# A change to a kernel

A Trainium2 kernel in raw Bass. Each change is traced through the code before it is run; then its result is given, and at the end why.

## The inputs

From the reference program:

~~~python
D_MODEL = 1024
BATCH = 1
SEQ = 128
DEPTH = 2
DEC_BATCH = 1
DEC_SEQ = 128
PAST_LEN = 128
GRID_W = 64
ROPE_THETA = 10000.0
NORM_EPS = 1e-6
Q_BLOCK = 128
RET_HEADS = 4
RET_QK_DIM = 64
RET_V_DIM = 64
RET_CHUNK = 128
DIFF_HEADS = 4
DIFF_QK_DIM = 32
DIFF_V_DIM = 2 * DIFF_QK_DIM
MLA_HEADS = 8
MLA_Q_LORA = 256
MLA_KV_LORA = 128
MLA_NOPE_DIM = 64
MLA_ROPE_DIM = 32
MLA_V_DIM = 64
RET_QK_W = RET_HEADS * RET_QK_DIM
RET_V_W = RET_HEADS * RET_V_DIM
DIFF_QK_W = DIFF_HEADS * 2 * DIFF_QK_DIM
DIFF_V_W = DIFF_HEADS * DIFF_V_DIM
MLA_V_W = MLA_HEADS * MLA_V_DIM
MIX_W = RET_V_W + DIFF_V_W + MLA_V_W
IN_SPLITS = (RET_QK_W, RET_QK_W, RET_V_W, RET_V_W, DIFF_QK_W, DIFF_QK_W, DIFF_V_W, MLA_Q_LORA, MLA_KV_LORA, MLA_ROPE_DIM)
IN_W = sum(IN_SPLITS)
N_EXPERTS = 64
TOP_K = 6
N_GROUPS = 8
TOPK_GROUPS = 4
EXPERT_FF = 256
SHARED_FF = 256
ROUTED_SCALE = 2.5
EXPERT_BLOCK = 128
kernel_name = 'hybrid_ret_diff_mla_moe_dit_step'
~~~

The reference program's inputs, by name, type and shape:

~~~text
x_prompt: float32 [1, 128, 1024]
x_sample: float32 [1, 128, 1024]
cache_diff_k: float32 [1, 2, 4, 128, 64]
cache_diff_v: float32 [1, 2, 4, 128, 64]
cache_mla_ckv: float32 [1, 2, 128, 128]
cache_mla_kpe: float32 [1, 2, 128, 32]
state_ret_fwd: float32 [1, 2, 4, 64, 64]
state_ret_bwd: float32 [1, 2, 4, 64, 64]
c: float32 [1, 1024]
c_ctx: float32 [1024]
w_ada: float32 [2, 1024, 6144]
b_ada: float32 [2, 6144]
norm_mix: float32 [2, 1024]
norm_ffn: float32 [2, 1024]
norm_final: float32 [1024]
w_in: float32 [2, 1024, 2208]
ret_decay_fwd: float32 [2, 4]
ret_decay_bwd: float32 [2, 4]
diff_lambda: float32 [2, 4, 32]
diff_subln: float32 [2, 64]
mla_q_norm: float32 [2, 256]
mla_w_uq: float32 [2, 256, 768]
mla_kv_norm: float32 [2, 128]
mla_w_ukv: float32 [2, 128, 1024]
w_out: float32 [2, 1024, 1024]
router_w: float32 [2, 1024, 64]
router_bias: float32 [2, 64]
exp_w_gate: float32 [2, 64, 1024, 256]
exp_w_up: float32 [2, 64, 1024, 256]
exp_w_down: float32 [2, 64, 256, 1024]
sh_w_gate: float32 [2, 1024, 256]
sh_w_up: float32 [2, 1024, 256]
sh_w_down: float32 [2, 256, 1024]
~~~

## The kernel

This version passes the check below. Parts that the changes do not touch are left out, as marked.

~~~python
import math
from contextlib import ExitStack
import numpy as np
import concourse.bass as bass
from concourse import mybir
F32 = mybir.dt.float32
BF16 = mybir.dt.bfloat16
I32 = mybir.dt.int32
U32 = mybir.dt.uint32
ALU = mybir.AluOpType
ACT = mybir.ActivationFunctionType
AX = mybir.AxisListType
P = 128
D = 1024
NC_ = D // P
G = 2
T = G * P
DEPTH = 2
# ... lines 19 to 21 left out
RET_H, RET_D = 4, 64
DIF_H, DIF_D, DIF_V = 4, 32, 64
MLA_H, MLA_N, MLA_R, MLA_V = 8, 64, 32, 64
MLA_QK = MLA_N + MLA_R
Q_LORA, KV_LORA = 256, 128
# ... lines 27 to 32 left out
FIXED = 4
TURNS = 10
QUAD_CAP, PAIR_CAP = 32, 64
ROUNDS = 2 + 2 * TURNS
PER_TURN = 6
UP_TURN, DOWN_TURN = 1, 2
ARENA = 18816
TAKEN, NEVER = 3.0e38, -3.0e38
def quad_at(m):
    return FIXED + PER_TURN * m
def pair_at(m):
    return FIXED + PER_TURN * m + 4
# ... lines 45 to 50 left out
def shape_constants():
# ... lines 52 to 82 left out
    first = np.maximum(FIXED - i, 0) * 1e6 + (P - i)
# ... lines 84 to 123 left out
def trunk(nc, t, out):
    ctx = ExitStack()
    with ctx:
# ... lines 127 to 130 left out
        RING = 4
# ... lines 132 to 134 left out
        xT = sb("xT", [P, NC_, T])
        xh = sb("xh", [P, 2, NC_, T])
        xn, hT = xh[:, 0], xh[:, 1]
        at = CO["order"] + P
# ... lines 139 to 158 left out
        small = sb("small", [P, 512])
        arena = sb("arena", [P, ARENA])
        flag_i = sb("flag_i", [1, DEPTH], I32)
        order_i = sb("order_i", [1, DEPTH, E], I32)
        at = [0]
# ... lines 164 to 167 left out
        def split(ap, *sizes):
            o, parts = 0, []
            for n in sizes:
                parts.append(ap[:, o:o + n])
                o += n
            return parts
# ... lines 174 to 196 left out
        a_q, a_k, a_s = split(dn[:, 1].rearrange("p j n -> p (j n)"), 2 * T, 2 * T, 8 * P)
# ... lines 198 to 200 left out
        a_v, a_x, a_kd, a_dm = split(dn[:, 2].rearrange("p j n -> p (j n)"), G * 256, 4 * P, 2 * 256, 4 * P)
# ... lines 202 to 205 left out
        prob = xn.rearrange("p c t -> p (c t)").rearrange("p (b n) -> p b n", b=2)
        mixT = xn
        at[0] = 0
        h_tok = carve(G * D).rearrange("p (g c t) -> p g c t", g=G, c=NC_)
        final_gain = carve(D)
# ... lines 211 to 215 left out
        yy = carve(D).rearrange("p (c t) -> p c t", c=NC_)
# ... lines 217 to 224 left out
        top8 = carve(G * 8).rearrange("p (g a) -> p g a", g=G)
        gleft = carve(G * 8).rearrange("p (g a) -> p g a", g=G)
        eleft = carve(G * E).rearrange("p (g e) -> p g e", g=G)
        hit = carve(1024)
        posu = carve(G * E).rearrange("p (g e) -> p g e", g=G)
# ... lines 230 to 235 stand in the diff
        turned_in = hit[0:E, 512:1024].rearrange("p (a t) -> p a t", a=4)
        pos = carve(G * E).rearrange("p (e g) -> p e g", g=G)
        wgt = carve(G * E).rearrange("p (e g) -> p e g", g=G)
        over_gated = carve(G * P).rearrange("p (g s) -> p g s", g=G)
# ... lines 240 to 244 left out
        fifth_dn = carve(2 * D).rearrange("p (j n) -> p j n", j=2)
        fourth_dn = carve(2 * D).rearrange("p (j n) -> p j n", j=2)
        PS = ctx.enter_context(nc.psum_tensor("PS", [P, 8, 512], F32))
        def C(name, w=P, parts=P):
            return cst[0:parts, CO[name]:CO[name] + w]
        def col(name, w=1):
            o = CO["cols"] + COL[name]
            return cst[:, o:o + w]
# ... lines 253 to 270 left out
        names = """const_in x_in small_in gain_in router_in router_done weights_used store_done
# ... lines 272 to 279 left out
            ret_s sT_ready ret_x cross_ready t_k ktok_ready d_rot d_roped uq qm_ready
            ret_o ret_sum ret_std ret_mixed kv_p kv_ready kpe_rot kpe_roped q_rot q_roped
            ukv_k km_a km_rows ukv_v vm_ready
            s_half s_ready nb_ready exp_done p_scaled dt_turned dt_out pt_turned pt_even pt_odd pv_done o_done dif_sum dif_std dif_normed
            t_mix mixT_a mixT_d wo_done x_bank
# ... lines 285 to 291 stand in the diff
               "w sel pe xg silu hid out y".split()} for l in range(DEPTH)]
        items = stream_items()
        number = {it: n for n, it in enumerate(items)}
        ends = [number[("shared", l, 0)] + 1 for l in range(DEPTH)]
        starts = [0] + ends[:-1]
        item_slot, expert_slot = {}, []
        for l in range(DEPTH):
            off = 0 if l == 0 else expert_slot[l - 1][1]
            for n in range(starts[l], ends[l]):
                item_slot[n] = (off + n - starts[l]) % RING
            expert_slot.append([(off + ends[l] - starts[l] + j) % RING for j in range(RING)])
        loaded_at, cum, fixed_at = {}, [0] * RING, []
        for l in range(DEPTH):
# ... lines 305 to 307 left out
            for j in range(RING - 1):
                cum[expert_slot[l][j]] += 32
            fixed_at.append([cum[expert_slot[l][j]] for j in range(RING - 1)])
        UQ, UKV = 2 * MLA_H * MLA_QK, MLA_H * (MLA_N + MLA_V)
        def w_ada_view(it):
            _, l, q = it
            third, quarter = divmod(q, 4)
            return t["w_ada"][l].rearrange("(p c) n -> p c n", c=NC_)[:, 2 * quarter:2 * quarter + 2,
                                                                      third * THIRD:(third + 1) * THIRD]
        items_ada = [("ada", n // 12, n % 12) for n in range(12 * DEPTH)]
        ada_flushed = (0, 4, 16)
        stores_in_layer = 6
        def ada_here(step, l, *places):
            for at in places:
                for n in ADA_AT[l].get(at, []):
                    step(n)
        PIECE_AT = {2: 1, 3: 2, 0: 3, 1: 4}
        def projected(eng, l, k, part):
            if part == 0:
# ... lines 327 to 332 left out
        def x_steps(k):
            return sum(len(steps_of(i)) for i in range(1, k + 1))
# ... lines 335 to 349 left out
        def unit_small(i, what):
            o = 340 + 16 * what + 8 * (i % 2)
            return small[:, o:o + maps_of(i)]
        def chain(eng, own):
            count = [0]
            def link(ins):
                count[0] += 1
                ins.then_inc(own, 1)
                eng.wait_ge(own, count[0])
            told = {}
            def settle(name):
                told[name] = told.get(name, 0) + 1
                eng.wait_ge(S[name], told[name])
# ... lines 363 to 369 left out
        def expert_in(sp, l, at):
            return sp.value_load(order_i[0:1, l, at], min_val=0, max_val=E - 1)
# ... lines 372 to 389 left out
        def _(sp):
# ... lines 391 to 402 left out
            def load_fixed(j, l):
                slot = expert_slot[l][j]
                for half in range(2):
                    sp.dma_start(gu_block(j, l, half), gate_or_up(l, j, half)).then_inc(gu_loaded[slot], 16)
            def load_fixed_dn(j, l):
                sp.dma_start(dn_block(j if j < RING - 1 else RING), down(l, j)).then_inc(S["fixed_dn_in"], 16)
            def load_quad(j, l, x, part):
                if part == 2:
                    sp.dma_start(dn_block(j), down(l, x)).then_inc(S["quad_dn_in"], 16)
                else:
                    sp.dma_start(gu_block(j, l, part), gate_or_up(l, x, part)
                                 ).then_inc(S["quad_up_in" if part else "quad_gate_in"], 16)
            def load_pair(j, l, x, part):
                if part == 2:
                    sp.dma_start(dn_block(j), down(l, x)).then_inc(S["pair_dn_in"], 16)
                else:
                    sp.dma_start(gu_block(j, l, part), gate_or_up(l, x, part)
                                 ).then_inc(S["pair_up_in" if part else "pair_gate_in"], 16)
            sp.dma_start(xT[:, :, :].rearrange("p c t -> p (c t)"), t["packed_x"]).then_inc(S["x_in"], 16)
            sp.dma_start(cst[:, :], t["packed_first"]).then_inc(S["const_in"], 16)
            for l in range(DEPTH):
                for n in range(starts[l], ends[l]):
# ... lines 425 to 427 left out
                    if n - starts[l] >= RING:
                        sp.wait_ge(S["weights_used"], n - RING + 1)
# ... lines 430 to 436 left out
                    elif it[0] == "w_in":
# ... lines 438 to 441 left out
                    elif it[0] == "w_out":
# ... lines 443 to 450 left out
                    elif it[0] == "mla":
# ... lines 452 to 454 left out
                    else:
                        for half, name in enumerate(("gate", "up")):
                            sp.dma_start(gu[:, slot, half * NC_ * FF:(half + 1) * NC_ * FF],
# ... lines 458 to 461 left out
                        sp.dma_start(dn[:, RING - 1].rearrange("p j n -> p (j n)"),
                                     t["sh_w_down"][l].rearrange("(p j) n -> p (j n)", j=2)
                                     ).then_inc(S["sh_dn_in"], 16)
                for j in range(RING - 1):
                    sp.wait_ge(S["weights_used"], ends[l] - RING + j + 1)
# ... lines 467 to 474 left out
                for half in range(2):
                    sp.dma_start(gu_block(RING, l, half), gate_or_up(l, FIXED - 1, half)).then_inc(S["last_fixed_in"], 16)
                load_fixed_dn(FIXED - 1, l)
                r0, used = ROUNDS * l, [S[n] for n in ("gate_done", "up_done", "down_done")]
                sp.wait_ge(S["order_ready"], l + 1)
                x3 = expert_in(sp, l, slice(quad_at(0) + 3, quad_at(0) + 4))
# ... lines 481 to 484 left out
                xf = expert_in(sp, l, slice(pair_at(0), pair_at(0) + 1))
                xs = [expert_in(sp, l, slice(quad_at(0) + j, quad_at(0) + j + 1)) for j in range(3)] + [x3]
                for part in range(3):
                    sp.wait_ge(used[part], r0 + 1)
                    for j in range(2):
                        load_quad(j, l, xs[j], part)
                sp.wait_ge(used[0], r0 + 2)
                load_quad(2, l, xs[2], 0)
                load_pair(RING, l, xf, 0)
                sp.wait_ge(used[1], r0 + 2)
                load_quad(2, l, xs[2], 1)
                load_pair(RING, l, xf, 1)
# ... lines 497 to 506 stand in the diff
                    for part in range(2):
                        for j in range(1, 4):
                            load_quad(j, l, xs[j], part)
                    sp.wait_ge(used[2], m * 2 + (r0 + 3))
                    load_pair(0, l, xl, 2)
                    for part in range(2):
                        sp.wait_ge(used[part], m * 2 + (r0 + 4))
                        load_quad(0, l, xs[0], part)
                    for j in range(1, 4):
# ... lines 516 to 528 stand in the diff
            for name in ("hid_ready",):
                pool.sem_inc(S[name], BEFORE)
            for o in ov:
                for name in ("pe", "xg", "hid", "y"):
                    pool.sem_inc(o[name], BEFORE)
            for l in range(DEPTH):
                if l > 0:
                    pool.wait_ge(S["x_bank"], x_steps(2 * l))
# ... lines 537 to 542 left out
        def _(act):
            link, settle = chain(act, S["act_own"])
# ... lines 545 to 548 left out
            settle("cond_ready")
            def ada(n):
# ... lines 551 to 555 left out
                A(rada[:, :], PS[:, 7, :], ACT.Copy).then_inc(S["ada_r"], 1)
                settle("ada_r")
            def norm(k):
                if k % 2:
                    A(small[:, 500:501], col("eps"), ACT.Sqrt)
                for b, cs in enumerate(steps_of(k)):
                    if k == 0:
                        act.wait_ge(S["x_in"], 16)
                    else:
                        act.wait_ge(S["x_bank"], x_steps(k - 1) + b + 1)
                    A(hT[:, cs[0]:cs[-1] + 1, :], xT[:, cs[0]:cs[-1] + 1, :], ACT.Square).then_inc(S["sq_ready"], len(cs))
                act.wait_ge(S["ss_ready"], k + 1)
                A(small[:, 0:T], PS[:, 5, 0:T], ACT.Sqrt, bias=col("eps"), scale=1.0 / D).then_inc(S["std_ready"], 1)
# ... lines 569 to 573 left out
                l, w = divmod(k, 2)
                act.wait_ge(S["amp_ready"], k + 1)
                for c in range(NC_):
                    act.wait_ge(S["xn_ready"], NC_ * k + c + 1)
                    A(hT[:, c, 0:P], xn[:, c, 0:P], ACT.Identity, scale=amp[:, w, c, 0:1],
                      bias=mod[:, l, 3 * w, c, 0:1]).then_inc(S["h_a"], 1)
            for l in range(DEPTH):
                U0 = UNITS * l
                def exps(i):
                    act.wait_ge(S["nb_ready"], U0 + i + 1)
                    w = 8 * P // maps_of(i)
                    for j in range(maps_of(i)):
                        ins = A(prob[:, i % 2, j * w:j * w + w], map_at(i, j), ACT.Exp,
                                bias=unit_small(i, NEG_MAX)[:, j:j + 1], scale=unit_scale(i),
                                accum_out=unit_small(i, SUM)[:, j:j + 1])
                    ins.then_inc(S["exp_done"], 1)
                def turned_maps(i):
                    act.wait_ge(S["dt_turned"], 3 * l + i + 1)
                    A(probT[:, i % 2, 0:4], PS[:, unit_bank(i), :].rearrange("p (t q) -> p t q", t=4),
                      ACT.Copy).then_inc(S["dt_out"], 1)
                def odd_half(i):
                    act.wait_ge(S["pt_turned"], 2 * (3 * l + i - 2))
                    A(probT[:, i % 2, 4:8], PS[:, unit_bank(i) + 1, :].rearrange("p (t q) -> p t q", t=4),
                      ACT.Copy).then_inc(S["pt_odd"], 1)
                def store(dst, src):
                    act.dma_start(dst, src).then_inc(S["store_done"], 16)
# ... lines 600 to 603 left out
                A(dqT, PS[:, 4, :].rearrange("p (c t) -> p c t", c=2), ACT.Copy).then_inc(S["dq_ready"], 1)
# ... lines 605 to 607 left out
                A(small[:, 300:302], small[:, 298:300], ACT.Exp).then_inc(S["decay_exps"], 1)
                def values_and_latent(g):
# ... lines 610 to 612 left out
                    A(cqn[:, g], PS[:, 4 + g, 256:512], ACT.Copy).then_inc(S["cq_raw"], 1)
# ... lines 614 to 624 left out
                A(small[:, 312:314], small[:, 310:312], ACT.Sqrt, bias=col("eps"),
                  scale=1.0 / KV_LORA).then_inc(S["latent_std"], 1)
# ... lines 627 to 630 left out
                A(cqT, PS[:, 5, :].rearrange("p (c t) -> p c t", c=2), ACT.Copy).then_inc(S["cqT_ready"], 1)
# ... lines 632 to 634 left out
                A(kpeT[0:MLA_QK, 0:3:2, :], PS[0:MLA_QK, 4, 2 * P:4 * P].rearrange("p (k t) -> p k t", k=2),
                  ACT.Copy).then_inc(S["ckvT_ready"], 1)
                def queries(b):
                    act.wait_ge(S["uq"], 4 * l + b + 1)
                    A(qmT[0:MLA_QK, 2 * b:2 * b + 2, :], PS[0:MLA_QK, 5 - b % 2, :].rearrange("p (h t) -> p h t", h=2),
                      ACT.Copy).then_inc(S["qm_ready"], 1)
# ... lines 641 to 650 left out
                for h in range(MLA_H):
# ... lines 652 to 654 left out
                    A(kmT[0:64, h], PS[at:at + 64, k_bank(h // 2), 0:3 * P].rearrange("p (k t) -> p k t", k=3),
                      ACT.Copy).then_inc(S["km_a"], 1)
                for k in range(3):
# ... lines 658 to 661 left out
                    A(vm[:, k], PS[:, 5 - k % 2, :], ACT.Copy).then_inc(S["vm_ready"], 1)
# ... lines 663 to 672 left out
                A(qT, PS[:, 5, :].rearrange("p (c t) -> p c t", c=2), ACT.Copy).then_inc(S["qk_ready"], 1)
# ... lines 674 to 676 left out
                A(kT, PS[:, 4, :].rearrange("p (c t) -> p c t", c=2), ACT.Copy,
                  scale=RET_D ** -0.5).then_inc(S["qk_ready"], 1)
# ... lines 679 to 682 left out
                A(small[:, 478:486], small[:, 470:478], ACT.Sqrt, bias=col("eps"),
                  scale=1.0 / DIF_V).then_inc(S["dif_std"], 1)
# ... lines 685 to 694 left out
                A(mixT[:, 2:4, :], PS[:, 3, :].rearrange("p (k t) -> p k t", k=2), ACT.Copy).then_inc(S["mixT_a"], 1)
                act.wait_ge(S["ret_sum"], l + 1)
                A(small[:, 328:336], small[:, 320:328], ACT.Sqrt, bias=col("eps"),
                  scale=1.0 / RET_D).then_inc(S["ret_std"], 1)
                act.wait_ge(S["kv_p"], l + 1)
                A(kv_out[0:64], PS[0:64, 4, :].rearrange("p (d h e) -> p d h e", d=2, h=4),
                  ACT.Copy).then_inc(S["kv_ready"], 1)
                act.wait_ge(S["kv_ready"], l + 1)
                for d, name in enumerate(("ret_fwd", "ret_bwd")):
# ... lines 704 to 710 left out
                if l == DEPTH - 1:
                    act.dma_start(final_gain, t["norm_final"].partition_broadcast(P)).then_inc(S["gain_in"], 16)
                for g in range(G):
                    act.wait_ge(S["t_h"], 2 * l + g + 1)
                    A(h_tok[:, g], PS[:, 2 * g:2 * g + 2, :].rearrange("p b (c t) -> p (b c) t", c=4), ACT.Copy
                      ).then_inc(S["h_tok_a"], 1)
                def results(n):
                    half = slice(64 * n, 64 * n + 64)
                    return A(yy[:, :, half], PS[:, 7 - n, :].rearrange("p (t c) -> p c t", c=NC_), ACT.Copy)
                act.wait_ge(S["counted"], l + 1)
                A(turned_in, PS[0:E, 7, :].rearrange("p (a t) -> p a t", a=4), ACT.Copy).then_inc(S["turned_masks"], 1)
                act.wait_ge(S["sh_gate"], l + 1)
                A(shs, PS[:, 5, :].rearrange("p (j t) -> p j t", j=2), ACT.Silu).then_inc(S["sh_silu"], 1)
                r0, g0 = ROUNDS * l, ROUNDS * l
                act.wait_ge(S["gathered"], 2 * g0 + 1)
                A(xg[:, 0:4], PS[:, 4, :].rearrange("p (c t) -> p c t", c=4), ACT.Copy).then_inc(S["xg_a"], 1)
                def hidden_and_results(m, u, last=False):
                    act.wait_ge(S["up_done"], m * 2 + (r0 + u + 1))
                    A(sact, PS[:, 5, 0:FF], ACT.Silu).then_inc(S["silu_ready"], 1)
                    if not last:
                        act.wait_ge(S["gathered"], m * 4 + (2 * (g0 + u + 1) + 1))
                        A(xg[:, 0:4], PS[:, 4, :].rearrange("p (c t) -> p c t", c=4), ACT.Copy).then_inc(S["xg_a"], 1)
                    for n in range(2):
                        act.wait_ge(S["down_a" if n == 0 else "down_done"], m * 2 + (r0 + u + 1))
                        results(n).then_inc(S["y_out"], 1)
                for u in range(2):
                    hidden_and_results(0, u)
                with act.Fori(0, TURNS - 1) as m:
                    for u in (2, 3):
                        hidden_and_results(m, u)
                hidden_and_results(TURNS - 1, 2)
                o = ov[l]
                with act.If(over_flag(act, l) > 0):
                    with act.Fori(0, E) as e:
                        for w in range(OW):
                            act.wait_ge(o["pe"], e * (PE_STEPS * OW) + (PE_STEPS * w + GATHERED))
                            A(over_xg[:, 0:4], PS[:, 4, :].rearrange("p (c t) -> p c t", c=4), ACT.Copy
                              ).then_inc(o["xg"], 1)
                            act.wait_ge(o["pe"], e * (PE_STEPS * OW) + (PE_STEPS * w + UPPED))
                            A(sact, PS[:, 5, 0:FF], ACT.Silu).then_inc(o["silu"], 1)
                            for n in range(2):
# ... lines 752 to 768 stand in the diff
            link, settle = chain(v, S["dve_own"])
            tt, ts, stt = v.tensor_tensor, v.tensor_scalar, v.scalar_tensor_tensor
            v.wait_ge(S["x_in"], 16)
            v.wait_ge(S["const_in"], 16)
            def ada(third):
                la, q = divmod(third, 3)
                v.wait_ge(S["ada_sel"], third + 1)
                tt(mod[:, la, 2 * q:2 * q + 2], PS[:, 6, 0:32].rearrange("p (s c g) -> p s c g", s=2, g=G),
                   bc(b_ada[:, la, 2 * q:2 * q + 2], 3, G), ALU.add).then_inc(S["ada_mod"], 1)
                settle("ada_mod")
# ... lines 779 to 783 left out
            def amplify(k):
                l, w = divmod(k, 2)
# ... lines 786 to 788 left out
                stt(amp[:, w], mod[:, l, 3 * w + 1], 1.0, bc(gains[:, 2 * w + l], 2, G), ALU.add,
                    ALU.mult).then_inc(S["amp_ready"], 1)
                settle("amp_ready")
            def norm(k):
                v.wait_ge(S["std_ready"], k + 1)
                link(v.reciprocal(small[:, 0:T], small[:, 0:T]))
                l, w = divmod(k, 2)
                def normed(c):
                    tt(xn[:, c], xT[:, c], small[:, 0:T], ALU.mult).then_inc(S["xn_ready"], 1)
                def modulated(c):
                    v.wait_ge(S["xn_ready"], NC_ * k + c + 1)
                    ts(hT[:, c, P:T], xn[:, c, P:T], amp[:, w, c, 1:2], mod[:, l, 3 * w, c, 1:2], ALU.mult,
# ... lines 801 to 814 left out
            for l in range(DEPTH):
                lam_init = lam_init_of(l)
                U0 = UNITS * l
                def negated_max(i):
# ... lines 819 to 825 left out
                    settle("nb_ready")
# ... lines 827 to 831 left out
                def scaled(i):
# ... lines 833 to 836 left out
                    tt(maps, maps, bc(unit_small(i, INV_SUM), 2, 8 * P // n), ALU.mult).then_inc(S["p_scaled"], 1)
# ... lines 838 to 874 left out
                def rope(dst_views, src, cos, sin, tmp, done):
                    link(tt(tmp, src, sin, ALU.mult))
                    link(tt(dst_views, dst_views, cos, ALU.mult))
                    tt(dst_views, dst_views, tmp, ALU.add).then_inc(S[done], 1)
# ... lines 879 to 886 left out
                v.tensor_reduce(small[:, 298:300], prod, AX.X, ALU.add).then_inc(S["decay_args"], 1)
# ... lines 888 to 902 left out
                tt(dkT[:, :, 2], dkT[:, :, 2], tmp[:, 2:4], ALU.add).then_inc(S["d_roped"], 1)
# ... lines 904 to 1016 left out
                v.wait_ge(S["store_done"], 16 * stores_in_layer * (l + 1))
                v.wait_ge(S["ada_mod"], ADA_BY[l])
                def add_squares(cs, last=False):
                    v.wait_ge(S["sq_ready"], NC_ * (2 * l + 1) + cs[-1] + 1)
# ... lines 1021 to 1027 left out
                for b, cs in enumerate(STEPS[0]):
# ... lines 1029 to 1037 left out
                    ins.then_inc(S["x_bank"], 1)
# ... lines 1039 to 1046 left out
                for g in range(G):
                    for a in range(GROUPS):
                        last = v.max(gtop[:, g, a], selv[:, g, 8 * a:8 * a + 8])
                link(last)
                link(tt(gsc, gtop[:, :, :, 0], gtop[:, :, :, 1], ALU.add))
                def take_top(src, k, dst):
                    for g in range(G):
                        last = v.max(top8[:, g], src[:, g])
                    link(last)
                    link(v.memset(top8[:, :, k:8], NEVER))
                    for g in range(G):
                        last = v.match_replace(dst[:, g], top8[:, g], src[:, g], TAKEN)
# ... lines 1059 to 1069 left out
                tt(score, score, bc(gsum[:, 2:4], 2, E), ALU.mult).then_inc(S["weighed"], 1)
# ... lines 1071 to 1079 left out
                r0, g0, s0_ = ROUNDS * l, ROUNDS * l, ROUNDS * l
# ... lines 1081 to 1116 left out
                def these(n, at):
                    return slice(G * at, G * (at + n))
                def turned_out():
                    return v.tensor_copy(turned_back, PS[:, 6, :])
                def hidden_and_choice(m, u, gate_next, choose_after, shared=False):
                    b = u % 2
                    v.wait_ge(S["silu_ready"], m * 2 + (r0 + u + 1))
                    tt(hh, sact, PS[:, 5, FF:2 * FF], ALU.mult).then_inc(S["hid_ready"], 1)
                    if shared:
                        v.wait_ge(S["sh_silu"], l + 1)
                        v.wait_ge(S["weights_used"], number[("shared", l, 0)] + 1)
                        tt(shh, shs, PS[:, 7, :].rearrange("p (j t) -> p j t", j=2), ALU.mult).then_inc(S["sh_h"], 1)
                    v.wait_ge(S["turned"], m * 2 + (r0 + u + 1))
# ... lines 1130 to 1138 left out
                hidden_and_choice(0, 0, (2, 2, True), (4, these(4, quad_at(0))))
                hidden_and_choice(0, 1, (4, these(4, quad_at(0))), (2, these(2, pair_at(0))))
                for m in range(DOWN_TURN + 1):
                    hidden_and_choice(m, 2, (2, these(2, pair_at(m))), (4, these(4, quad_at(m + 1))))
                    hidden_and_choice(m, 3, (4, these(4, quad_at(m + 1))), (2, these(2, pair_at(m + 1))),
                                      shared=(m == UP_TURN))
                with v.Fori(DOWN_TURN + 1, TURNS - 1) as m:
                    step = G * PER_TURN
                    hidden_and_choice(m, 2, (2, bass.ds(m * step + G * pair_at(0), 4)),
                                      (4, bass.ds(m * step + G * quad_at(1), 8)))
                    hidden_and_choice(m, 3, (4, bass.ds(m * step + G * quad_at(1), 8)),
                                      (2, bass.ds(m * step + G * pair_at(1), 4)))
                hidden_and_choice(TURNS - 1, 2, (2, these(2, pair_at(TURNS - 1))), None)
                o = ov[l]
                with v.If(over_flag(v, l) > 0):
                    with v.Fori(0, E) as e:
                        for w in range(OW):
                            v.wait_ge(o["pe"], e * (PE_STEPS * OW) + (PE_STEPS * w + BEFORE))
                            p_ap = pos.rearrange("p e g -> p (e g)")[:, bass.ds(e * 2, 2)]
                            w_ap = wgt.rearrange("p e g -> p (e g)")[:, bass.ds(e * 2, 2)]
                            cap = cst[:, bass.ds(e + (CO["cols"] + COL["cap"]), 1)]
                            ts(fl[:, 0:2], p_ap, cap, float(-P * w), ALU.subtract, ALU.add).then_inc(o["sel"], 1)
                            v.wait_ge(o["sel"], e * (3 * OW) + (3 * w + 1))
                            tt(onehot[0], bc(C("iota"), 1, G), bc(fl[:, 0:2], 2, P), ALU.is_equal).then_inc(o["sel"], 1)
                            v.wait_ge(o["sel"], e * (3 * OW) + (3 * w + 2))
                            tt(over_gated, onehot[0], bc(w_ap, 2, P), ALU.mult).then_inc(o["sel"], 1)
# ... lines 1165 to 1168 left out
                            tt(hh, sact, PS[:, 5, FF:2 * FF], ALU.mult).then_inc(o["hid"], 1)
                            v.wait_ge(o["pe"], e * (PE_STEPS * OW) + (PE_STEPS * w + TURNED))
                            turned_out().then_inc(o["out"], 1)
                hidden_and_choice(TURNS - 1, 3, None, None)
                for c in range(NC_):
                    if c % 2 == 0:
                        v.wait_ge(S["combined"], 4 * l + c // 2 + 1)
                    for g in range(G):
                        tk = slice(g * P, g * P + P)
                        ins = stt(xT[:, c, tk], PS[:, c // 2, (c % 2) * T + g * P:(c % 2) * T + g * P + P],
                                  mod[:, l, 5, c, g:g + 1], xT[:, c, tk], ALU.mult, ALU.add)
# ... lines 1180 to 1195 stand in the diff
            def turn(dst, src, parts=P):
                return pe.transpose(dst, src, ident[0:parts, 0:parts])
            pe.wait_ge(S["const_in"], 16)
            def piece(it):
                n = number[it]
                pe.wait_ge(gu_loaded[item_slot[n]], loaded_at[it])
                return gu[:, item_slot[n], :]
            def ada_select(third):
# ... lines 1204 to 1206 left out
                for c in range(4):
                    ins = mmul(PS[:, 6, 0:32].rearrange("p (j c g) -> p c j g", j=4, c=4)[:, c], rada[:, c * P:c * P + P],
                               col("sel", 8), start=True, stop=True)
                ins.then_inc(S["ada_sel"], 1)
            def ada(n, flush=False):
                w = piece(items_ada[n])
                third, quarter = divmod(n, 4)
# ... lines 1214 to 1225 left out
            def norm(k):
                for c in range(NC_):
                    if k % 2:
                        pe.wait_ge(S["sq_summed"], k // 2 + 1)
                        ins = mmul(PS[:, 5, 0:T], C("ones"), hT[:, 0], start=True, stop=True)
                        break
                    if any(c == cs[0] for cs in steps_of(k)):
                        pe.wait_ge(S["sq_ready"], NC_ * k + [cs[-1] for cs in steps_of(k) if c == cs[0]][0] + 1)
                    ins = mmul(PS[:, 5, 0:T], C("ones"), hT[:, c], start=(c == 0), stop=(c == NC_ - 1))
# ... lines 1235 to 1248 left out
            for l in range(DEPTH):
# ... lines 1250 to 1255 left out
                def tok(g):
                    return lambda k: hT[:, k, g * P:g * P + P]
# ... lines 1258 to 1263 left out
                def differential_scores(i, half):
# ... lines 1265 to 1276 left out
                    ins.then_inc(S["s_ready" if half else "s_half"], 1)
# ... lines 1278 to 1509 left out
                for c in range(NC_):
# ... lines 1511 to 1518 left out
                    elif c % 2 or c == NC_ - 2:
# ... lines 1520 to 1522 left out
                for k in range(NC_):
                    pe.wait_ge(S["h_a"], NC_ * (2 * l + 1) + k + 1)
                    pe.wait_ge(S["h_d"], NC_ * (2 * l + 1) + k + 1)
                    for g in range(G):
                        ins = mmul(PS[:, 4, g * E:g * E + E], hT[:, k, g * P:g * P + P], w_rt[:, k * E:k * E + E],
                                   start=(k == 0 and g == 0), stop=(k == NC_ - 1), skip_group_check=True)
                ins.then_inc(S["router_done"], 1)
                for g in range(G):
                    for c in range(NC_):
                        ins = turn(PS[:, 2 * g + c // 4, (c % 4) * P:(c % 4) * P + P], hT[:, c, g * P:g * P + P])
                    ins.then_inc(S["t_h"], 1)
                w = piece(("shared", l, 0)).rearrange("p (u k t j) -> p u k j t", u=2, k=NC_, j=2)
                def shared_part(bank, u, j, ks):
                    for k in ks:
                        ins = mmul(PS[:, bank, j * T:j * T + T], w[:, u, k, j], hT[:, k, :], start=(k == 0),
# ... lines 1538 to 1556 left out
                for a, x in enumerate((posu, score)):
                    for g in range(G):
                        ins = turn(PS[0:E, 7, (2 * a + g) * P:(2 * a + g + 1) * P], x[:, g])
                ins.then_inc(S["counted"], 1)
                shared_part(5, 0, 1, range(4, NC_)).then_inc(S["sh_gate"], 1)
                r0, g0 = ROUNDS * l, ROUNDS * l
                def gather(b, half):
                    for c in range(4 * half, 4 * half + 4):
                        for g in range(G):
# ... lines 1566 to 1573 stand in the diff
                            ins.then_inc(told, 1)
                    return ins
                def turn_pair(gated):
                    for j in range(2):
                        turn(PS[:, 6, j * P:j * P + P], hh.rearrange("p (t j) -> p j t", j=2)[:, j])
                    for g in range(G):
                        ins = turn(PS[:, 6, (2 + g) * P:(3 + g) * P], gated[:, g])
# ... lines 1581 to 1594 left out
                def shared_down():
                    pe.wait_ge(S["sh_dn_in"], 16 * (l + 1))
                    pe.wait_ge(S["sh_h"], l + 1)
                    wd = dn[:, RING - 1].rearrange("p j (c t) -> p j c t", c=NC_)
# ... lines 1599 to 1608 left out
                def expert_round(m, u, gus, dns, gates_in, ups_in, downs_in, last=False, between=None):
# ... lines 1610 to 1612 left out
                    pe.wait_ge(S["hid_ready"], m * 2 + (r0 + u + BEFORE))
                    for half, loads in enumerate((gates_in, ups_in)):
                        for loaded, count in loads:
                            pe.wait_ge(loaded, count)
                        for k in range(NC_):
                            for h, weights in enumerate(gus):
# ... lines 1619 to 1628 stand in the diff
                        between()
                    pe.wait_ge(S["hid_ready"], m * 2 + (r0 + u + 1 + BEFORE))
                    pe.wait_ge(S["gated_ready"], m * 2 + (g0 + u + 1))
                    turn_pair(gated).then_inc(S["turned"], 1)
                    if not last:
                        pe.wait_ge(S["xg_a"], m * 2 + (g0 + u + 2))
                        gather(1 - b, 1).then_inc(S["gathered"], 1)
                    pe.wait_ge(S["turn_out"], m * 2 + (r0 + u + 1))
# ... lines 1637 to 1639 left out
                    for n in range(2):
                        for j in range(2):
                            for h, weights in enumerate(dns):
# ... lines 1643 to 1646 left out
                own = [gate_up(j) for j in range(RING)]
                fixed_in = [(gu_loaded[expert_slot[l][j]], fixed_at[l][j]) for j in range(RING - 1)]
# ... lines 1649 to 1651 left out
                t0 = TURNS * l + 1
# ... lines 1653 to 1657 left out
                def pair(m, last=False, between=None):
                    expert_round(m, 3, ((block_of(fifth_gate), block_of(fifth_up)), own[0]), (fifth_dn, dn[:, 0]),
                                 [(S["pair_gate_in"], m * 32 + 32 * t0)], [(S["pair_up_in"], m * 32 + 32 * t0)],
                                 (S["pair_dn_in"], m * 32 + 32 * t0), last=last, between=between)
# ... lines 1662 to 1664 left out
                with pe.Fori(DOWN_TURN + 1, TURNS - 1) as m:
                    quad(m)
                    pair(m)
                quad(TURNS - 1)
                o = ov[l]
                with pe.If(over_flag(pe, l) > 0):
                    pe.wait_ge(S["xg_a"], ROUNDS * (l + 1))
                    pe.wait_ge(S["xg_b"], ROUNDS * (l + 1))
                    pe.wait_ge(S["y_out"], 2 * (r0 + ROUNDS - 1))
                    with pe.Fori(0, E) as e:
                        for w in range(OW):
                            pe.wait_ge(o["y"], e * (2 * OW) + (2 * w + BEFORE))
                            scatter()
# ... lines 1678 to 1694 left out
                                for j in range(2):
                                    ins = mmul(PS[:, 7 - n, :], hidT[:, j * P:j * P + P],
                                               dn[:, 1, j, 512 * n:512 * n + 512], start=(j == 0), stop=(j == 1))
                                ins.then_inc(o["pe"], 1)
                    pe.wait_ge(o["y"], 2 * OW * E + BEFORE)
# ... lines 1700 to 1711 stand in the diff
         ("mla_kpe", (1, DEPTH, P, MLA_R)), ("ret_fwd", (1, DEPTH, RET_H, RET_D, RET_D)),
         ("ret_bwd", (1, DEPTH, RET_H, RET_D, RET_D))]
PACKED = ("x_prompt", "x_sample", "c_ctx", "c", "b_ada", "norm_mix", "norm_ffn", "cache_diff_k", "cache_diff_v",
          "cache_mla_ckv", "cache_mla_kpe", "state_ret_fwd", "state_ret_bwd", "router_bias", "diff_subln", "mla_kv_norm",
          "mla_q_norm", "diff_lambda", "ret_decay_fwd", "ret_decay_bwd")
def laid_out(i):
# ... lines 1718 to 1722 left out
    first = [shape_constants(), by_partition(i["c_ctx"]), by_partition(i["c"]), by_partition(i["b_ada"]),
             by_partition(i["norm_mix"]), by_partition(i["norm_ffn"])]
    kpe = np.zeros((P, DEPTH, P), np.float32)
    kpe[MLA_N:MLA_QK] = i["cache_mla_kpe"][0].transpose(2, 0, 1)
    k = i["cache_diff_k"][0].reshape(DEPTH, 2, 2, P, 2 * DIF_D).transpose(2, 4, 0, 1, 3)
    states = np.stack([i[n][0].reshape(DEPTH, 2, 2, RET_D, RET_D) for n in ("state_ret_fwd", "state_ret_bwd")])
    rows = np.concatenate([i[n].reshape(DEPTH, -1) for n in ("router_bias", "diff_subln", "mla_kv_norm", "mla_q_norm",
# ... lines 1730 to 1738 left out
    named["packed_x"], named["packed_first"] = x, np.concatenate(first, axis=1)
# ... lines 1740 to 1755 left out
~~~

## The check

Each version is built for the chip and then run in the instruction-level simulator with its race detector on. The run must end, and the outputs must be finite and agree with the reference within bounds. A version can fail by a data race, a semaphore race, a deadlock, NaN or inf, wrong values, a read of memory that it has not written, or a refusal by the build. The simulator fills memory that was never written with NaN and refuses most reads of bytes that still belong to an earlier tile.

## Change 1, to the kernel above

~~~diff
--- before.py
+++ after.py
@@ -230,6 +230,8 @@
         gmask = carve(G * 8).rearrange("p (g a) -> p g a", g=G)
         mask = carve(G * E).rearrange("p (g e) -> p g e", g=G)
         gsum = carve(8)
+        y_tok = arena[:, 0:G * D].rearrange("p (g n) -> p g n", g=G)
+        y_gained = xn.rearrange("p c t -> p (c t)")[:, 0:D]
         key_row, above, chosen = (hit[0:E, E * n:E * n + E] for n in range(3))
         key_col, rank = hit[0:E, 3 * E:3 * E + 1], hit[0:E, 3 * E + 1:3 * E + 2]
         counts = hit[0:E, 3 * E + 2:3 * E + 4]
@@ -285,7 +287,7 @@
             sig_exp routed weighed tallied placed counted turned_masks ranked ordered sorted flag_ready t_h h_tok_a sh_gate sh_silu sh_h
             zeroed sel_ready gated_ready gathered xg_a xg_b silu_ready hid_ready turned turn_out down_a y_out
             combined
-            turned_y y_sq y_ms y_std y_done act_own dve_own""".split()
+            turned_y y_sq y_ms y_std y_rstd y_gained y_prompt y_sample act_own dve_own""".split()
         S = {n: sem(n) for n in names}
         gu_loaded = [sem(f"gu_loaded{j}") for j in range(RING)]
         ov = [{n: sem(f"over{l}_{n}") for n in
@@ -497,10 +499,10 @@
                 sp.wait_ge(used[2], r0 + 2)
                 load_quad(2, l, xs[2], 2)
                 load_pair(RING, l, xf, 2)
-                with sp.Fori(0, TURNS - 1) as m:
-                    xl = expert_in(sp, l, bass.ds(m * PER_TURN + (pair_at(0) + 1), 1))
-                    xs = [expert_in(sp, l, bass.ds(m * PER_TURN + (quad_at(1) + j), 1)) for j in range(4)]
-                    xf = expert_in(sp, l, bass.ds(m * PER_TURN + pair_at(1), 1))
+                def turn_loads(m, at, last=False):
+                    xl = expert_in(sp, l, at(pair_at(0) + 1))
+                    xs = [expert_in(sp, l, at(quad_at(1) + j)) for j in range(4)]
+                    xf = expert_in(sp, l, at(pair_at(1)))
                     for part in range(2):
                         sp.wait_ge(used[part], m * 2 + (r0 + 3))
                         load_pair(0, l, xl, part)
@@ -516,13 +518,22 @@
                         load_quad(j, l, xs[j], 2)
                     sp.wait_ge(used[2], m * 2 + (r0 + 4))
                     load_quad(0, l, xs[0], 2)
-                    for part in range(3):
+                    for part in range(2 if last else 3):
                         load_pair(RING, l, xf, part)
+                    return xf
+                with sp.Fori(0, TURNS - 2) as m:
+                    turn_loads(m, lambda x: bass.ds(m * PER_TURN + x, 1))
+                m = TURNS - 2
+                xf = turn_loads(m, lambda x: slice(m * PER_TURN + x, m * PER_TURN + x + 1), last=True)
                 xl = expert_in(sp, l, slice(pair_at(TURNS - 1) + 1, pair_at(TURNS - 1) + 2))
                 for part in range(3):
                     sp.wait_ge(used[part], r0 + ROUNDS - 1)
                     load_pair(0, l, xl, part)
+                    if part == 1:
+                        load_pair(RING, l, xf, 2)
                 over_loads(sp, l)
+            sp.wait_ge(S["y_sample"], 1)
+            sp.dma_start(out["y_sample"][0], y_tok[:, 1]).then_inc(S["store_done"], 16)
         @block.gpsimd
         def _(pool):
             pool.memset(condw[:, :, :], 0.0).then_inc(S["zeroed"], 1)
@@ -752,17 +763,19 @@
                                 act.wait_ge(o["pe"], e * (PE_STEPS * OW) + (PE_STEPS * w + DOWNED + n))
                                 results(n).then_inc(o["y"], 1)
                 hidden_and_results(TURNS - 1, 3, last=True)
+            A(small[:, 500:501], col("eps"), ACT.Sqrt)
             for b in range(4):
-                g, half = divmod(b, 2)
+                half, g = divmod(b, 2)
                 act.wait_ge(S["turned_y"], b + 1)
-                A(hT[:, 2 * b:2 * b + 2, :].rearrange("p c t -> p (c t)"), PS[:, 4 + b, :], ACT.Square,
+                A(hT[:, 2 * b:2 * b + 2, :].rearrange("p c t -> p (c t)"), PS[:, 4 + 2 * g + half, :], ACT.Square,
                   accum_out=small[:, 2 * g + half:2 * g + half + 1]).then_inc(S["y_sq"], 1)
             act.wait_ge(S["y_ms"], 1)
             A(small[:, 6:8], small[:, 4:6], ACT.Sqrt, bias=col("eps"), scale=1.0 / D).then_inc(S["y_std"], 1)
-            y_tok = arena[:, 0:G * D].rearrange("p (g n) -> p g n", g=G)
-            for g, name in enumerate(("y_prompt", "y_sample")):
-                act.wait_ge(S["y_done"], g + 1)
-                act.dma_start(out[name][0], y_tok[:, g]).then_inc(S["store_done"], 16)
+            act.wait_ge(S["y_rstd"], 1)
+            act.wait_ge(S["y_gained"], 1)
+            A(y_tok[:, 0], y_gained, ACT.Copy, scale=small[:, 6:7]).then_inc(S["y_prompt"], 1)
+            settle("y_prompt")
+            act.dma_start(out["y_prompt"][0], y_tok[:, 0]).then_inc(S["store_done"], 16)
             act.wait_ge(S["store_done"], 16 * (stores_in_layer * DEPTH + 2))
         @block.vector
         def _(v):
@@ -1180,16 +1193,20 @@
                     if c % 2:
                         ins.then_inc(S["x_bank"], 1)
                         settle("x_bank")
+            def by_token(g):
+                return PS[:, 4 + 2 * g:6 + 2 * g, :].rearrange("p b n -> p (b n)").rearrange("p (c t) -> p t c", c=NC_)
+            gain = final_gain.rearrange("p (t c) -> p t c", c=NC_)
+            v.wait_ge(S["gain_in"], 16)
+            v.wait_ge(S["turned_y"], 4)
+            v.wait_ge(S["y_sq"], 3)
+            tt(y_gained.rearrange("p (t c) -> p t c", c=NC_), by_token(0), gain, ALU.mult).then_inc(S["y_gained"], 1)
             v.wait_ge(S["y_sq"], 4)
             tt(small[:, 4:6], small[:, 0:4:2], small[:, 1:4:2], ALU.add).then_inc(S["y_ms"], 1)
             v.wait_ge(S["y_std"], 1)
-            link(v.reciprocal(small[:, 6:8], small[:, 6:8]))
-            v.wait_ge(S["gain_in"], 16)
-            y_tok = arena[:, 0:G * D].rearrange("p (g n) -> p g n", g=G)
-            for g in range(G):
-                stt(y_tok[:, g].rearrange("p (t c) -> p c t", c=NC_),
-                    PS[:, 4 + 2 * g:6 + 2 * g, :].rearrange("p b (c t) -> p (b c) t", c=4), small[:, 6 + g:7 + g],
-                    final_gain.rearrange("p (t c) -> p c t", c=NC_), ALU.mult, ALU.mult).then_inc(S["y_done"], 1)
+            v.reciprocal(small[:, 6:8], small[:, 6:8]).then_inc(S["y_rstd"], 1)
+            settle("y_rstd")
+            stt(y_tok[:, 1].rearrange("p (t c) -> p t c", c=NC_), by_token(1), small[:, 7:8], gain, ALU.mult,
+                ALU.mult).then_inc(S["y_sample"], 1)
         @block.tensor
         def _(pe):
             mmul = pe.matmul
@@ -1566,8 +1583,8 @@
                             ins = mmul(PS[:, 4, (c % 4) * P:(c % 4) * P + P], h_tok[:, g, c], onehot[b][:, g],
                                        start=(g == 0), stop=(g == 1))
                     return ins
-                def scatter(told=None, first=False):
-                    for c in range(NC_):
+                def scatter(told=None, first=False, cs=range(NC_)):
+                    for c in cs:
                         ins = mmul(PS[:, c // 2, (c % 2) * T:(c % 2) * T + T], yy[:, c], selT,
                                    start=(first and c % 2 == 0), stop=False, skip_group_check=True)
                         if told is not None and c % 2:
@@ -1619,10 +1636,15 @@
                                 ins = mmul(PS[w * h:w * h + w, 5, FF * half:FF * half + FF], xg[:, k, w * h:w * h + w],
                                            weights[half][:, k], start=(k == 0), stop=(k == NC_ - 1))
                         ins.then_inc(S["up_done" if half else "gate_done"], 1)
+                        if last and half == 0:
+                            pe.wait_ge(S["y_out"], m * 4 + 2 * (r0 + u))
+                            scatter(cs=range(5))
                     if not last:
                         pe.wait_ge(S["sel_ready"], m * 2 + (r0 + u + 2))
                         gather(1 - b, 0).then_inc(S["gathered"], 1)
-                    if u > 0:
+                    if last:
+                        scatter(cs=range(5, NC_))
+                    elif u > 0:
                         pe.wait_ge(S["y_out"], m * 4 + 2 * (r0 + u))
                         scatter(first=(u == 1))
                     if between is not None:
@@ -1700,12 +1722,12 @@
                 pair(TURNS - 1, last=True)
                 pe.wait_ge(S["y_out"], 2 * (r0 + ROUNDS))
                 scatter(told=S["combined"])
-            for g in range(G):
-                for c in range(NC_):
-                    if g == 0 and c % 2 == 0:
-                        pe.wait_ge(S["x_bank"], x_steps(2 * DEPTH - 1) + c // 2 + 1)
-                    ins = turn(PS[:, 4 + 2 * g + c // 4, (c % 4) * P:(c % 4) * P + P], xT[:, c, g * P:g * P + P])
-                    if c % 4 == 3:
+            for step in range(NC_ // 2):
+                pe.wait_ge(S["x_bank"], x_steps(2 * DEPTH - 1) + step + 1)
+                for g in range(G):
+                    for c in (2 * step, 2 * step + 1):
+                        ins = turn(PS[:, 4 + 2 * g + c // 4, (c % 4) * P:(c % 4) * P + P], xT[:, c, g * P:g * P + P])
+                    if step % 2:
                         ins.then_inc(S["turned_y"], 1)
 _OUTS = [("y_prompt", (1, P, D)), ("y_sample", (1, P, D)), ("diff_k", (1, DEPTH, DIF_H, P, 2 * DIF_D)),
          ("diff_v", (1, DEPTH, DIF_H, P, DIF_V)), ("mla_ckv", (1, DEPTH, P, KV_LORA)),
~~~

### Trace

1. The diff, hunk by hunk.
- Carve area: `y_tok` becomes an early view of `arena[:, 0:2048]`. `y_gained` is a new view of the first 1024 columns of `xn`.
- Names: `y_done` goes; `y_rstd`, `y_gained`, `y_prompt` and `y_sample` come.
- Sync loads: the turn loop becomes `turn_loads`, run 0..7 in `Fori` and once with m = 8. The last RING down load moves later. The `y_sample` store moves to sync.
- Scalar tail: a Sqrt warm-up, a new bank order, and `y_prompt` made by a Copy with scale.
- Vector tail: an early product into `y_gained`, then the reciprocal, then `y_sample`.
- Tensor: `scatter` gains `cs`; in the last round it splits into chunks 0..4 and 5..7. The final transposes go by `step`, then `g`.

2. Do the turn loads still cover every turn? Before, m ran 0..8. Now `sp.Fori(0, TURNS - 2)` gives 0..7 and `m = TURNS - 2` gives 8. For m = 0, xl is entry 9, xs are 10..13 and xf is 14. For m = 8, xl is 8·6+9 = 57, xs are 58..61 and xf is 62. The final xl is pair_at(9)+1 = 63. The waits `m * 2 + (r0 + 3)` and `(r0 + 4)` become r0+19 and r0+20 at m = 8, as the old loop's last trip had. Nothing is missed or loaded twice. The lambda reads `m` only while called, so rebinding `m` later does no harm.

3. Can the delayed `load_pair(RING, l, xf, 2)` deadlock or overwrite live data? Its slot was last read by pair 8, and sync waited `used[2]` at r0+20 before returning from `turn_loads`. It now also waits `used[1]` at r0+21, which quad 9's up matmuls raise. Quad 9 uses the quad loads, not this block, so there is no cycle. Pair 9 needs `pair_dn_in` at 9·32 + 32·t0: one increment comes from RING and one from block 0, both still issued before `over_loads`. The threshold needs all increments, so their order does not matter. The RING part precedes the wait `used[2]` r0+21, raised by quad 9's down, which is independent.

4. Register use on sync: six more loaded values now stand outside the loop. The lines and builder policy that would give the total are not printed, so no refusal can be derived.

5. Split scatter. Pair 9 has m = 9, u = 3, so the wait is 36 + 2(r0+3) = 2(r0+21). Scalar gives two `y_out` per round, so that is round 20's results. Scalar's `hidden_and_results(TURNS - 1, 2)` needs quad 9's up matmuls, the `gathered` count and quad 9's down groups, all issued before pair 9 on the tensor queue. There is no cycle.
 Does the scatter now read `yy` or `selT` at a bad time? `yy` is next written after `down_a` of round 21, issued later in tensor order; the Trainium skill's TensorE page says matmuls start and complete in program order. `selT` is presumably part of what `turned_out` replaces; that follows `turned`, after both parts. If the overflow branch ran, tensor waited `o["y"]` at 2·OW·E + BEFORE, so `yy` is complete too.

6. Does the split disturb accumulation? Chunks 0..4 write banks 0, 1 and half of 2; chunks 5..7 finish 2 and 3, all with `start=False`. The up group between them starts in bank 5, and the PSUM page says a first matmul clears only its own bank's bits. Each chunk is still scattered once, as 0..4 and 5..7 cover 0..7. The old call had `first=False` at u = 3 as well. `told` is absent here, as before, so `combined` keeps four increments per layer.

7. Final transposes, by hand. Step 0 writes c = 0, 1 into banks 4 (g 0) and 6 (g 1). Step 1 writes c = 2, 3 there and raises `turned_y` to 1 (bank 4 whole) and 2 (bank 6 whole). Step 2 writes banks 5 and 7; step 3 raises 3 (bank 5) and 4 (bank 7).
 Scalar: b = 0 is half 0, g 0, bank 4; b = 1 bank 6; b = 2 bank 5; b = 3 bank 7. The match is exact. While scalar reads 4 or 6, tensor writes only 5 or 7; while it reads 5, tensor writes 7.
 Bank 6 is now written sooner. Its earlier readers were `turned_out`, waited for through `turn_out`, and `results(1)`, waited for through `y_out` at 2(r0+22). The waits on `x_bank` rise per pair of chunks, and vector's residual reads banks 0..3. No conflict arises.

8. Sums. Accumulators land in columns 0, 2, 1, 3. The add takes `small[:, 0:4:2]` and `small[:, 1:4:2]`, giving 0+1 for g 0 and 2+3 for g 1. Right.

9. Is vector's early product clear of scalar in PSUM? It reads banks 4 and 5 after `turned_y` 4 and `y_sq` 3, when scalar has finished 4, 6 and 5. Scalar's remaining square is on bank 7. `by_token(1)` follows `y_sq` 4 and reads 6 and 7; scalar reads no PSUM after that. Each operation has only one PSUM tensor input, as the PSUM page demands.

10. Layout. Flat index c·128 + t of the two banks is viewed as `p t c`; the gain and outputs are `(t c)`, also `p t c`. The old code paired the same elements in c, t order. Shapes are [128, 128, 8] throughout.

11. Who holds `xn` and `y_tok` bytes before? `y_gained` is written after `turned_y` 4, so every earlier tensor read, the last pair included, is complete. `xn`'s norm readers, scalar's `h_a` and vector itself, come long before. Scalar's squares write `hT`, the other half of `xh`. `y_tok` covers `h_tok`, whose gathers are tensor reads, also behind `turned_y`; `final_gain` is carved after it, so it is not overlapped.

12. Scalar tail. The Sqrt warm-up writes column 500 from `eps`; `norm` writes the same scratch, and no printed line reads it. Column 6 is written by scalar, inverted by vector after `y_std`, and read by scalar after `y_rstd`. `y_gained` is waited for separately. `settle("y_prompt")` orders the store after the copy completes. Is Copy with a per-partition scale legal? The tables page says bias and scale may be immediates or per-partition pointers; id 128 or 129 gets its own operand handling, but no ban is stated.

13. Vector tail: the reciprocal increments `y_rstd` and `settle` makes vector wait for it before the `stt` reads column 7. `gain_in` is waited for at 16 before the first use of the gain. `y_sample` then releases sync's DMA of the other half of `y_tok`.

14. `store_done`: 12 layer stores plus two, now from scalar and sync. The final scalar wait needs 16·14, every increment. Both final stores follow vector's wait for 192, so that earlier threshold cannot be filled by them. No printed user of `y_done` remains.

15. Weighing: no printed line shows a fault. The riskiest new access is the product's read of banks 4 and 5 beside scalar's squares, closed by `v.wait_ge(S["y_sq"], 3)` with the reordered `divmod(b, 2)`. Small doubts remain over sync registers and the pointer scale on Copy. The forecast is a pass.

Verdict before the run: it passes the check (chance of passing: 86 in 100).

### Result

The version passed the check. It also gave the right result on a Trainium2 chip.

## Why change 1 passed

A near version failed with a semaphore race:

~~~text
SemaphoreRace: Activation (I-1761) waits for semaphore $229 y_done >= 1, which can be met by DVE (I-3208) (incremented it to 1) and also by Activation (I-1759) (incremented it to 2): on hardware the wait may pass after either.
~~~

From that version to this one:

~~~diff
--- before.py
+++ after.py
@@ -288,5 +288,5 @@
             zeroed sel_ready gated_ready gathered xg_a xg_b silu_ready hid_ready turned turn_out down_a y_out
             combined
-            turned_y y_sq y_ms y_std y_rstd y_gained y_done act_own dve_own""".split()
+            turned_y y_sq y_ms y_std y_rstd y_gained y_prompt y_sample act_own dve_own""".split()
         S = {n: sem(n) for n in names}
         gu_loaded = [sem(f"gu_loaded{j}") for j in range(RING)]
@@ -533,5 +533,5 @@
                         load_pair(RING, l, xf, 2)
                 over_loads(sp, l)
-            sp.wait_ge(S["y_done"], 2)
+            sp.wait_ge(S["y_sample"], 1)
             sp.dma_start(out["y_sample"][0], y_tok[:, 1]).then_inc(S["store_done"], 16)
         @block.gpsimd
@@ -774,6 +774,6 @@
             act.wait_ge(S["y_rstd"], 1)
             act.wait_ge(S["y_gained"], 1)
-            A(y_tok[:, 0], y_gained, ACT.Copy, scale=small[:, 6:7]).then_inc(S["y_done"], 1)
-            settle("y_done")
+            A(y_tok[:, 0], y_gained, ACT.Copy, scale=small[:, 6:7]).then_inc(S["y_prompt"], 1)
+            settle("y_prompt")
             act.dma_start(out["y_prompt"][0], y_tok[:, 0]).then_inc(S["store_done"], 16)
             act.wait_ge(S["store_done"], 16 * (stores_in_layer * DEPTH + 2))
@@ -1207,5 +1207,5 @@
             settle("y_rstd")
             stt(y_tok[:, 1].rearrange("p (t c) -> p t c", c=NC_), by_token(1), small[:, 7:8], gain, ALU.mult,
-                ALU.mult).then_inc(S["y_done"], 1)
+                ALU.mult).then_inc(S["y_sample"], 1)
         @block.tensor
         def _(pe):
~~~

The easiest place to break was the end, where the prompt and sample rows are finished on different engines. The scalar engine's Copy waits for `y_rstd`. The vector engine's `stt` comes after `settle("y_rstd")`. Nothing orders the two against each other.

In the near version both incremented `y_done`, and `settle("y_done")` waits for 1. The message says I-1761's wait for 1 can be met by DVE I-3208 (to 1) or by Activation I-1759 (to 2). From the differing lines, these are likely the sample `stt` and the Copy. On the vector engine's increment, the scalar engine could start its store of `y_tok[:, 0]` before its own Copy had finished; that outcome was not run.

Here the Copy increments `y_prompt`, and `settle("y_prompt")` waits for that alone. The `stt` increments `y_sample`, and sync waits for that at 1, so each wait has one producer. The rule comes from the message: a threshold must not be reachable by a different, unordered increment. `store_done` may still have two issuers, because its last wait of 16·14 needs every increment.

The squares and the early product are kept apart by `v.wait_ge(S["y_sq"], 3)` together with the `divmod(b, 2)` order.

The trace in hindsight. The forecast was right. Steps 7 and 9 close the PSUM risk, and step 14 closes the shared `store_done`. Steps 12 and 13 trace `y_prompt` and `y_sample` one by one, but never ask whether one shared count would do, so the danger seen in the near version is passed over.

One detail of step 7 is false: `turned_y` reaches 1 before the tensor engine transposes chunks 2 and 3 of g 1, so it may still write bank 6, not only 5 or 7, while the scalar engine reads bank 4. The banks differ, so the step's conclusion stands. The recount agrees: entries 57, 58 to 61, 62 and 63; waits r0+19, r0+20 and r0+21; `y_out` at 2(r0+21); sums in columns 0, 2, 1, 3; 14 stores.

Step 4 left the register total open, and step 5's "presumably" about `selT` rests on left-out lines. The result settles the register doubt and the scale operand on Copy: the build accepted both, and the chip gave right values.

To carry over. When a change moves one of two finishing writes to another engine, check that each wait's threshold can be reached only by the increments it is meant for. Use one semaphore per producer, unless the wait needs the full count from all of them, or each increment it does not count is ordered after the wait or after the increments it counts.
